# A change to a kernel

A Trainium2 kernel in Tile for eight cores. Each change is traced through the code before it is run; then its result is given, and at the end why.

## The reference

~~~python
import jax, jax.numpy as jnp
from jax import lax
import numpy as np
D_MODEL = 1024
BATCH = 1
SEQ = 1024
DEPTH = 1
N_HEADS = 8
HEAD_DIM = 64
ATTN_WIDTH = N_HEADS * HEAD_DIM
IDX_HEADS = 8
IDX_DIM = 64
TOPK_MAX = 256
Q_BLOCK = 64
POOL_WIDTH = D_MODEL - ATTN_WIDTH
POOL_WINDOWS = (2, 4, 8, 16)
N_POOL_GROUPS = len(POOL_WINDOWS)
POOL_GROUP_DIM = POOL_WIDTH // N_POOL_GROUPS
D_FF = -(-8 * D_MODEL // (3 * 256)) * 256
ROPE_THETA = 10000.0
LN_EPS = 1e-5
ALPHA = (2.0 * DEPTH) ** 0.25
BETA = (8.0 * DEPTH) ** -0.25
N_MOD = 6
IN_SPLITS = (ATTN_WIDTH, ATTN_WIDTH, ATTN_WIDTH, POOL_WIDTH,
             IDX_HEADS * IDX_DIM, IDX_DIM, IDX_HEADS)
W_IN_COLS = sum(IN_SPLITS)
kernel_name = "hymba_dsa_pool_deepnorm_adaln"
def layer_norm(x, g, b):
    xf = x.astype(jnp.float32)
    mu = jnp.mean(xf, axis=-1, keepdims=True)
    var = jnp.mean(jnp.square(xf - mu), axis=-1, keepdims=True)
    y = (xf - mu) * lax.rsqrt(var + LN_EPS)
    return (y * g.astype(jnp.float32) + b.astype(jnp.float32)).astype(x.dtype)
def rope(x, pos):
    d = x.shape[-1]
    inv_freq = ROPE_THETA ** (-jnp.arange(0, d, 2, dtype=jnp.float32) / d)
    ang = pos[:, None] * inv_freq[None, :]
    cos = jnp.cos(ang)[None, :, None, :]
    sin = jnp.sin(ang)[None, :, None, :]
    xf = x.astype(jnp.float32)
    x1, x2 = jnp.split(xf, 2, axis=-1)
    out = jnp.concatenate([x1 * cos - x2 * sin, x2 * cos + x1 * sin], axis=-1)
    return out.astype(x.dtype)
def dsa_sparse_attention(q, k, v, iq, ik, iw):
    B, S = q.shape[0], q.shape[1]
    k_sel = min(TOPK_MAX, S // 4)
    nblk = S // Q_BLOCK
    pos_k = jnp.arange(S)
    ik_f = ik.astype(jnp.float32)
    def to_blocks(a):
        return a.reshape((B, nblk, Q_BLOCK) + a.shape[2:]).swapaxes(0, 1)
    def one_block(args):
        qb, iqb, iwb, t0 = args
        pos_q = t0 + jnp.arange(Q_BLOCK)
        causal = pos_k[None, :] <= pos_q[:, None]
        logits = jnp.einsum('bqhd,bsd->bqhs', iqb.astype(jnp.float32), ik_f) * (IDX_DIM ** -0.5)
        w = iwb.astype(jnp.float32) * (IDX_HEADS ** -0.5)
        score = jnp.einsum('bqh,bqhs->bqs', w, jax.nn.relu(logits))
        score = jnp.where(causal[None], score, -jnp.inf)
        _, idx = lax.top_k(score, k_sel)
        kg = jax.vmap(lambda kb, ib: kb[ib])(k, idx)
        vg = jax.vmap(lambda vb, ib: vb[ib])(v, idx)
        valid = idx <= pos_q[None, :, None]
        s = jnp.einsum('bqhd,bqkhd->bhqk', qb.astype(jnp.float32),
                       kg.astype(jnp.float32)) * (HEAD_DIM ** -0.5)
        s = jnp.where(valid[:, None], s, -jnp.inf)
        p = jax.nn.softmax(s, axis=-1)
        o = jnp.einsum('bhqk,bqkhd->bqhd', p, vg.astype(jnp.float32))
        return o.astype(q.dtype)
    starts = jnp.arange(nblk, dtype=jnp.int32) * Q_BLOCK
    out = lax.map(one_block, (to_blocks(q), to_blocks(iq), to_blocks(iw), starts))
    return out.swapaxes(0, 1).reshape(B, S, N_HEADS * HEAD_DIM)
def causal_multiscale_pool(u):
    B, S = u.shape[0], u.shape[1]
    ug = u.reshape(B, S, N_POOL_GROUPS, POOL_GROUP_DIM).astype(jnp.float32)
    cs = jnp.concatenate([jnp.zeros((B, 1, N_POOL_GROUPS, POOL_GROUP_DIM), jnp.float32),
                          jnp.cumsum(ug, axis=1)], axis=1)
    t = jnp.arange(S)
    outs = []
    for g, win in enumerate(POOL_WINDOWS):
        start = jnp.maximum(t + 1 - win, 0)
        sums = cs[:, t + 1, g] - cs[:, start, g]
        cnt = (t + 1 - start).astype(jnp.float32)
        outs.append(sums / cnt[None, :, None])
    pooled = jnp.stack(outs, axis=2)
    return (pooled - ug).astype(u.dtype)
def hybrid_mixer(h, w_in, w_pool, pool_scale, w_o):
    B, S = h.shape[0], h.shape[1]
    proj = h @ w_in
    offs = list(np.cumsum(IN_SPLITS)[:-1])
    q, k, v, u, iq, ik, iw = jnp.split(proj, offs, axis=-1)
    pos = jnp.arange(S, dtype=jnp.float32)
    q = rope(q.reshape(B, S, N_HEADS, HEAD_DIM), pos)
    k = rope(k.reshape(B, S, N_HEADS, HEAD_DIM), pos)
    v = v.reshape(B, S, N_HEADS, HEAD_DIM)
    iq = rope(iq.reshape(B, S, IDX_HEADS, IDX_DIM), pos)
    ik = rope(ik[:, :, None, :], pos)[:, :, 0, :]
    attn = dsa_sparse_attention(q, k, v, iq, ik, iw)
    pooled = causal_multiscale_pool(u)
    pool_out = jnp.einsum('bsgc,gcd->bsgd', pooled, w_pool).reshape(B, S, POOL_WIDTH) * pool_scale
    return jnp.concatenate([attn, pool_out], axis=-1) @ w_o
def swiglu(h, w_gate, w_up, w_down):
    return (jax.nn.silu(h @ w_gate) * (h @ w_up)) @ w_down
def setup_float32(seed: int = 0) -> dict:
    key = jax.random.key(0)
    ks = jax.random.split(key, 16)
    f32 = jnp.float32
    x = jax.random.normal(ks[0], (BATCH, SEQ, D_MODEL), f32)
    c = jax.random.normal(ks[1], (BATCH, D_MODEL), f32)
    w_mod = jax.random.normal(ks[2], (DEPTH, D_MODEL, N_MOD * D_MODEL), f32) * (0.5 * D_MODEL ** -0.5)
    b_mod = 0.02 * jax.random.normal(ks[3], (DEPTH, N_MOD * D_MODEL), f32)
    col_scale = np.concatenate([
        np.full(ATTN_WIDTH, 1.0), np.full(ATTN_WIDTH, 1.0),
        np.full(ATTN_WIDTH, BETA), np.full(POOL_WIDTH, BETA),
        np.full(IDX_HEADS * IDX_DIM, 1.0), np.full(IDX_DIM, 1.0), np.full(IDX_HEADS, 1.0)
    ]).astype(np.float32) * (D_MODEL ** -0.5)
    w_in = jax.random.normal(ks[4], (DEPTH, D_MODEL, W_IN_COLS), f32) * jnp.asarray(col_scale)
    w_pool = jax.random.normal(ks[5], (DEPTH, N_POOL_GROUPS, POOL_GROUP_DIM, POOL_GROUP_DIM), f32) * (POOL_GROUP_DIM ** -0.5)
    pool_scale = 1.0 + 0.1 * jax.random.normal(ks[6], (DEPTH, POOL_WIDTH), f32)
    w_o = jax.random.normal(ks[7], (DEPTH, D_MODEL, D_MODEL), f32) * (BETA * D_MODEL ** -0.5)
    ln1_g = 1.0 + 0.02 * jax.random.normal(ks[8], (DEPTH, D_MODEL), f32)
    ln1_b = 0.02 * jax.random.normal(ks[9], (DEPTH, D_MODEL), f32)
    w_gate = jax.random.normal(ks[10], (DEPTH, D_MODEL, D_FF), f32) * (D_MODEL ** -0.5)
    w_up = jax.random.normal(ks[11], (DEPTH, D_MODEL, D_FF), f32) * (BETA * D_MODEL ** -0.5)
    w_down = jax.random.normal(ks[12], (DEPTH, D_FF, D_MODEL), f32) * (BETA * D_FF ** -0.5)
    ln2_g = 1.0 + 0.02 * jax.random.normal(ks[13], (DEPTH, D_MODEL), f32)
    ln2_b = 0.02 * jax.random.normal(ks[14], (DEPTH, D_MODEL), f32)
    return {"x": x, "c": c, "w_mod": w_mod, "b_mod": b_mod, "w_in": w_in,
            "w_pool": w_pool, "pool_scale": pool_scale, "w_o": w_o,
            "ln1_g": ln1_g, "ln1_b": ln1_b, "w_gate": w_gate, "w_up": w_up,
            "w_down": w_down, "ln2_g": ln2_g, "ln2_b": ln2_b}
def reference_float32(x, c, w_mod, b_mod, w_in, w_pool, pool_scale, w_o,
              ln1_g, ln1_b, w_gate, w_up, w_down, ln2_g, ln2_b):
    for l in range(DEPTH):
        mod = jax.nn.silu(c) @ w_mod[l] + b_mod[l]
        shift1, scale1, gate1, shift2, scale2, gate2 = [m[:, None, :] for m in jnp.split(mod, N_MOD, axis=-1)]
        h = x * (1.0 + scale1) + shift1
        mix = hybrid_mixer(h, w_in[l], w_pool[l], pool_scale[l], w_o[l])
        x = layer_norm(ALPHA * x + gate1 * mix, ln1_g[l], ln1_b[l])
        h = x * (1.0 + scale2) + shift2
        ffn = swiglu(h, w_gate[l], w_up[l], w_down[l])
        x = layer_norm(ALPHA * x + gate2 * ffn, ln2_g[l], ln2_b[l])
    return x
_drawn_inputs = setup_float32
def setup_float32(seed=0):
    import zlib
    import numpy as np
    out = dict(_drawn_inputs(seed))
    spreads = {}
    factors = {'b_mod': 8.0,
     'pool_scale': 8.0,
     'ln1_g': 8.841,
     'ln1_b': 8.357,
     'ln2_g': 7.54,
     'ln2_b': 7.87}
    for name, (base, spread) in spreads.items():
        noise = np.random.default_rng([zlib.crc32(name.encode()), seed]).standard_normal(out[name].shape)
        drawn = base * np.exp(spread * noise) if base else spread * noise
        out[name] = __import__('jax').numpy.asarray(drawn.astype(out[name].dtype))
    for name, factor in factors.items():
        out[name] = (out[name] * factor).astype(out[name].dtype)
    return out
def setup_inputs():
    return {k: jnp.asarray(v).astype(jnp.bfloat16) for k, v in setup_float32(0).items()}
def reference(**inputs):
    out = reference_float32(**{k: v.astype(jnp.float32) for k, v in inputs.items()})
    return jax.tree.map(lambda v: v.astype(jnp.bfloat16), out)
~~~

## The kernel

This version passes the check below. Parts that the changes do not touch are left out, as marked.

~~~python
import numpy as np
import ml_dtypes
import concourse.bass as bass
from concourse import mybir
from concourse.libnrt import PhysicalAddress, get_dma_mask_from_physical, logical_to_physical_core_id
from concourse.kernels.custom_comms.operand import DstId, remote_transfer
from statistics import NormalDist
from contextlib import ExitStack, contextmanager
BF = mybir.dt.bfloat16
F32 = mybir.dt.float32
I16 = mybir.dt.int16
I32 = mybir.dt.int32
A = mybir.AluOpType
AF = mybir.ActivationFunctionType
AX = mybir.AxisListType
ET = mybir.EngineType
RG = [list(range(8))]
ALPHA = 2.0 ** 0.25
EPS = 1e-5
WINS = (2, 4, 8, 16)
BW = 8192
NIT = 8
def input_shard_spec():
    return {}
def _tables():
# ... lines 26 to 32 left out
    for r in range(8):
# ... lines 34 to 43 left out
        pool[r, :, 0, :] *= np.tile((tok[:, None] // 128 == tok[None, :] // 128), (1, 4))
# ... lines 45 to 55 left out
    rot = np.zeros((128, 128), np.float32)
    for m in range(128):
        b, d = m // 64 * 64, m % 64
        if d < 32:
            rot[b + d + 32, m] = -1.0
        else:
            rot[b + d - 32, m] = 1.0
    ident = np.zeros((128, 2, 128), np.float32)
    ident[:, 0] = np.eye(128)
    ident[:, 1] = rot
    i24 = np.tile(np.arange(1, 25, dtype=np.float32)[None, None], (8, 128, 1))
    return (pool.astype(bf), cap.astype(bf), csT.astype(bf), ident.astype(bf),
            np.concatenate([row, i24], 2).astype(np.float32))
def kernel(tc, ins, outs):
# ... lines 70 to 80 left out
    la = nc.scalar.dma_start
    mm = nc.tensor.matmul
    V, S, G = nc.vector, nc.scalar, nc.gpsimd
    st = ExitStack()
    with st:
        P = st.enter_context(tc.sbuf_pool(name="P", bufs=1))
        ps = st.enter_context(tc.psum_pool(name="ps", bufs=1))
        st.enter_context(tc.manual_schedule(engines={ET.PE, ET.Activation, ET.DVE, ET.Pool, ET.SP}))
        def bank(shape=(128, 512), dt=F32):
            return ps.tile(list(shape), dt, name="mm", tag="mm", bufs=5)
        def w8(name, shape):
            return P.tile(list(shape), BF, name=name, tag="W8", bufs=9)
        def t_(name, shape, dt=BF, **kw):
            return P.tile(list(shape), dt, name=name, **kw)
        cT = t_("cT", [128, 8])
        la(out=cT[:], in_=ins["c"][0].rearrange("(k p) -> p k", p=128))
        ident = t_("ident", [128, 2, 128])
        w_ia = t_("w_ia", [128, 8, 584], tag="wia", bufs=1)
        for k in range(2):
            la(out=w_ia[:, k, :], in_=win_d[:, k, 2048:2632])
        la(out=ident[:], in_=T_id[:, :, :])
        pid = nc.sync.partition_id()
        def wm_tile(n):
            return P.tile([128, 8, 256], BF, name=n, tag="wm", bufs=2)
        brow = t_("brow", [1, 3, 256])
        hb = pid % 2
        goff = pid * 256 + 2048 + (pid // 4) * 2048
        def ld_mod(t, i, off):
            for k in range(0, 8, 2):
                ld(out=t[:, k:k + 2, :], in_=wmod_d[:, k:k + 2, bass.ds(off, 256)])
            ld(out=brow[:, i, :], in_=ins["b_mod"][0:1, bass.ds(off, 256)])
        def ld_win(t, c0, n=512):
            for k in range(8):
                ld(out=t[:, k, :], in_=win_d[:, k, c0:c0 + n])
        wmA = wm_tile("wmA")
        ld_mod(wmA, 0, pid * 256)
        x_own = t_("x_own", [128, 1024])
        xj = x_d.rearrange("(j q) d -> j q d", q=128)
        for k in range(2):
            ld(out=x_own[:, 512 * k:512 * k + 512], in_=xj[:, bass.ds(pid * 16, 16), 512 * k:512 * k + 512])
        cs = t_("cs", [128, 2, 128])
        for k in range(2, 8):
            ld(out=w_ia[:, k, :], in_=win_d[:, k, 2048:2632])
        ld(out=cs[:], in_=T_cs[bass.ds(pid, 1), :, :, :].rearrange("o p a b -> (o p) a b"))
        w_k, w_v, w_q, w_u = [w8(n, (128, 8, 512)) for n in ("w_k", "w_v", "w_q", "w_u")]
        ld_win(w_k, 512)
        rowt = t_("rowt", [128, 29], F32)
        ld(out=rowt[:], in_=T_row[bass.ds(pid, 1), :, :].rearrange("o p a -> (o p) a"))
        cap = t_("cap", [128, 1024], tag="e6", bufs=1)
        wmG = wm_tile("wmG")
        ld_mod(wmG, 1, goff)
        for k in range(2):
            ld(out=cap[:, 512 * k:512 * k + 512], in_=T_cap[bass.ds(pid, 1), :, 512 * k:512 * k + 512].rearrange("o p a -> (o p) a"))
        ld_win(w_q, 0)
        wo = t_("wo", [128, 8, 1024])
        wo_d = ins["w_o"][0].rearrange("(k p) n -> p k n", p=128)
        def ld_wo(ks):
            for k in ks:
                for s in range(2):
                    ld(out=wo[:, k, 512 * s:512 * s + 512], in_=wo_d[:, k, 512 * s:512 * s + 512])
        x_prev = t_("x_prev", [128, 1024], tag="e2", bufs=1)
        xo = x_d[112:1008, :].rearrange("(j q) d -> j q d", q=128)
        ptab = t_("ptab", [128, 2, 512], tag="e3", bufs=1)
        for k in range(2):
            c = slice(512 * k, 512 * k + 512)
            ld(out=x_prev[0:16, c], in_=x_d[bass.ds(((pid + 7) % 8) * 16, 16), c])
            ld(out=x_prev[16:128, c], in_=xo[:, bass.ds(pid * 16, 16), c])
            ld(out=ptab[:, k, :], in_=T_pool[bass.ds(pid, 1), :, k, :].rearrange("o p b -> (o p) b"))
        ld_win(w_v, 1024)
        wpool = t_("wpool", [128, 4, 128])
        psc = t_("psc", [128, 4])
        gTb = t_("gTb", [128, 2, 8])
        gb = t_("gb", [128, 4, 1024])
        wmB = wm_tile("wmB")
        ld_mod(wmB, 2, pid * 256 + 3072)
        ld(out=psc[:], in_=ins["pool_scale"][0].rearrange("(g d) -> d g", d=128))
        ld_win(w_u, 1536)
        ld(out=wpool[:], in_=ins["w_pool"][0].rearrange("g c d -> c g d"))
        ld_wo((4, 5, 6, 7, 0, 1, 2, 3))
        for i, n in enumerate(("ln1_g", "ln1_b")):
            ld(out=gTb[:, i, :], in_=ins[n][0].rearrange("(k p) -> p k", p=128))
        kA = w8("kA", (128, 8, 4, 128))
        hp = w8("hp", (128, 8, 512))
        wgd = ins["w_gate"][0].rearrange("(k p) n -> p k n", p=128)
        wud = ins["w_up"][0].rearrange("(k p) n -> p k n", p=128)
        wdd = ins["w_down"][0].rearrange("(m p) n -> p m n", p=128)
        NT = (4, 4, 3)
        wg, wu, wd = [], [], []
        def ld_ffn():
            for i, n in enumerate(NT):
                wg.append(w8(f"wg{i}", (128, 8, 128 * n)))
                wu.append(w8(f"wu{i}", (128, 8, 128 * n)))
                for t, d in ((wg[i], wgd), (wu[i], wud)):
                    for k in range(8):
                        ld(out=t[:, k, :], in_=d[:, k, bass.ds(hb * 1408 + 512 * i, 128 * n)])
                if i == 0:
                    for e, nm in enumerate(("ln1_g", "ln1_b")):
                        ld(out=gb[:, e, :], in_=ins[nm][0:1, :].broadcast_to([128, 1024]))
            for i, n in enumerate(NT):
                wd.append(w8(f"wd{i}", (128, n, 1024)))
                for m in range(n):
                    for s in range(2):
                        ld(out=wd[i][:, m, 512 * s:512 * s + 512], in_=wdd[:, bass.ds(hb * 11 + 4 * i + m, 1), 512 * s:512 * s + 512].rearrange("p o n -> p (o n)"))
            for i, n in enumerate(("ln2_g", "ln2_b")):
                ld(out=gb[:, 2 + i, :], in_=ins[n][0:1, :].broadcast_to([128, 1024]))
        @contextmanager
        def gather(dst, src, pat, **sizes):
            with tc.collective(replica_groups=RG, shared_outs=[dst], sems=1) as cc:
                (rs,) = cc.sems
                n = cc.remote_dma_broadcast_einops(dst, src, remote_sem=rs, repeat=pat, sizes=sizes or None)
                yield
                cc.wait_inc(rs, n, acquire=[dst])
        def allgather(dst, src, pat, **sizes):
            with gather(dst, src, pat, **sizes):
                pass
        epst = t_("epst", [128, 1], F32)
        G.memset(epst[:], EPS / ALPHA ** 2)
        zw = t_("zw", [128, 512], tag="rl", bufs=4)
        G.memset(zw[:], 0.0)
        hp5 = t_("hp5", [128, 1], F32)
# ... lines 201 to 207 left out
        ridx = t_("ridx", [128, 1024], F32)
# ... lines 209 to 214 left out
        pT = P.tile([128, 8, 8, 128], BF, name="pT", tag="big16")
# ... lines 216 to 222 left out
        S.activation(out=sc[:, 0, :], in_=cT[:], func=AF.Exp, scale=-1.0)
        V.tensor_scalar(out=sc[:, 1, :], in0=sc[:, 0, :], scalar1=1.0, scalar2=None, op0=A.add)
        V.reciprocal(out=sc[:, 2, :], in_=sc[:, 1, :])
        V.tensor_tensor(out=scb[:], in0=sc[:, 2, :], in1=cT[:], op=A.mult)
        scbb = t_("scbb", [128, 8, 128])
        def warm(n):
            pz = bank()
            for _ in range(n):
                mm(pz[:], lhsT=zw[:, 0:128], rhs=zw[:], start=True, stop=True)
        def mod_cols(w, i, dst, ev):
            pm = bank()
            mod_mm(w, i, pm)
            mine = t_(f"mine{i}", [128, 2], F32)
            ev(mine[:], pm[:, 0:2])
            allgather(dst[:], mine[:], "R p f -> S p R f")
        def mod_mm(w, i, pm):
            for c in range(2):
                for k in range(8):
                    mm(pm[:, c:c + 1], lhsT=w[:, k, 128 * c:128 * c + 128], rhs=scb[:, k:k + 1], start=k == 0, stop=False)
                mm(pm[:, c:c + 1], lhsT=brow[:, i, 128 * c:128 * c + 128], rhs=one1[:, 0:1], start=False, stop=True)
# ... lines 243 to 248 left out
        ptr = [ps.tile([128, 1024], BF, name="ptr", tag="tr"), bank((128, 1024), BF)]
# ... lines 250 to 254 left out
        V.tensor_scalar(out=s1p[:], in0=mT[:, 8:16], scalar1=1.0, scalar2=None, op0=A.add)
# ... lines 256 to 260 left out
        for k in range(0, 8, 2):
            V.tensor_copy(ikw[:, k:k + 2, :, :], w_ia[:, k:k + 2, 512:576].unsqueeze(2).broadcast_to([128, 2, 2, 64]))
        def proj(wf, ntile, nm):
            pq = bank()
            for m in range(ntile):
                for k in range(8):
                    mm(pq[:, 128 * m:128 * m + 128], lhsT=wf(k, m), rhs=hT[:, k, :], start=k == 0, stop=k == 7)
            n = 128 * ntile
            raw = t_(nm + "_raw", [128, ntile, 128], tag="raw", bufs=2)
            S.copy(raw[:].rearrange("p m t -> p (m t)"), pq[:, :n])
            return raw
        def rot(raw, ntile):
            pr = bank()
            mm(pr[:, :128 * ntile], lhsT=ident[:, 1, :], rhs=raw[:].rearrange("p m t -> p (m t)"), start=True, stop=True)
            return pr[:, :128 * ntile].rearrange("p (m t) -> p m t", t=128)
        def combine(E, raw, pr, ntile, nm, dst):
            t1 = t_(nm + "_t1", [128, ntile, 128], tag="rt1", bufs=2)
            t2 = t_(nm + "_t2", [128, ntile, 128], tag="rt2", bufs=2)
            E.tensor_tensor(out=t1[:], in0=raw[:], in1=cs[:, 0:1, :].broadcast_to([128, ntile, 128]), op=A.mult)
            E.tensor_tensor(out=t2[:], in0=pr, in1=cs[:, 1:2, :].broadcast_to([128, ntile, 128]), op=A.mult)
            E.tensor_tensor(out=dst[:], in0=t1[:], in1=t2[:], op=A.add)
# ... lines 282 to 284 left out
        def iq_tiles(ms):
            for m in ms:
                for k in range(8):
                    mm(pqi2[m // 2][:, 128 * (m % 2):128 * (m % 2) + 128], lhsT=w_ia[:, k, 128 * m:128 * m + 128], rhs=hT[:, k, :], start=k == 0, stop=k == 7)
# ... lines 289 to 296 left out
        def iq_copy(c):
            S.copy(iq_raw[:, 2 * c:2 * c + 2, :].rearrange("p m t -> p (m t)"), pqi2[c][:])
        def iq_finish(c):
            m0 = 2 * c
            pr = bank((128, 256))
            mm(pr[:], lhsT=ident[:, 1, :], rhs=iq_raw[:, m0:m0 + 2, :].rearrange("p m t -> p (m t)"), start=True, stop=True)
            t1 = t_(f"iqt1{c}", [128, 2, 128], tag="rt1", bufs=2)
            t2 = t_(f"iqt2{c}", [128, 2, 128], tag="rt2", bufs=2)
            V.tensor_tensor(out=t1[:], in0=iq_raw[:, m0:m0 + 2, :], in1=cs[:, 0:1, :].broadcast_to([128, 2, 128]), op=A.mult)
            V.tensor_tensor(out=t2[:], in0=pr[:].rearrange("p (m t) -> p m t", t=128), in1=cs[:, 1:2, :].broadcast_to([128, 2, 128]), op=A.mult)
            for a in range(2):
                p = slice(64 * a, 64 * a + 64)
                V.tensor_tensor(out=iqv[p, m0:m0 + 2, a, :], in0=t1[p, :, :], in1=t2[p, :, :], op=A.add)
            for a in range(2):
                p = slice(64 * a, 64 * a + 64)
                S.copy(iqB[p, m0:m0 + 2, 64 * a:64 * a + 64], iqv[p, m0:m0 + 2, a, 64:128])
        pw = bank()
        iw = t_("iw", [128, 8], F32)
        iwL = t_("iwL", [64, 8], F32)
# ... lines 316 to 325 left out
        V.tensor_scalar(out=iw[:], in0=pw[:, 0:8], scalar1=1.0 / (8.0 * 8.0 ** 0.5), scalar2=None, op0=A.mult)
        V.tensor_scalar(out=iwL[:], in0=pw[0:64, 8:16], scalar1=1.0 / (8.0 * 8.0 ** 0.5), scalar2=None, op0=A.mult)
        def diag(E, h):
            E.tensor_scalar(out=dg[:, h, :], in0=ident[:, 0, :], scalar1=iw[:, h:h + 1], scalar2=None, op0=A.mult)
        def diagB(E, m):
            E.tensor_scalar(out=dgB[0:64, m, 64:128], in0=ident[0:64, 0, 0:64], scalar1=iwL[:, 2 * m:2 * m + 1], scalar2=None, op0=A.mult)
            E.tensor_scalar(out=dgB[64:128, m, 64:128], in0=ident[64:128, 0, 64:128], scalar1=iw[64:128, 2 * m + 1:2 * m + 2], scalar2=None, op0=A.mult)
        for h in range(3):
            diag(V, h)
        for h in range(3, 8):
            diag(G, h)
        for m in range(4):
            diagB(G, m)
        kT = t_("kT", [128, 4, 128])
        iq_finish(1)
        sc0 = ps.tile([128, 512], F32, name="sc0", tag="big", bufs=2)
        sc1 = ps.tile([128, 512], F32, name="sc1", tag="big", bufs=2)
        ikV = ikA[:].rearrange("p r (j i) -> p j r i", i=16)
        tk = t_("tk", [128, 48], F32)
        c1 = lambda i: tk[:, i:i + 1]
        bst = t_("bst", [128, 8], F32)
        rls = {}
        seq = [(0, h) for h in range(8)] + [(1, m) for m in range(4)]
        def qk(n):
            s, h = seq[n]
            pl = bank()
            mm(pl[:], lhsT=(iqB if s else iqZ)[:, h, :], rhs=ikV[:, 4 * s:4 * s + 4, :, :], start=True, stop=True)
            rl = t_("rl", [128, 512], tag="rl", bufs=4)
            if n % 2 == 0 or n == 11:
                S.activation(out=rl[:], in_=pl[:], func=AF.Relu)
            else:
                V.tensor_scalar(out=rl[:], in0=pl[:], scalar1=0.0, scalar2=None, op0=A.max)
            rls[n] = rl
        def acc(n):
            s, h = seq[n]
            mm((sc1 if s else sc0)[:], lhsT=(dgB if s else dg)[:, h, :], rhs=rls[n][:], start=h == 0, stop=h == (3 if s else 7))
        def gate_rows():
            pg = bank()
            for k in range(8):
                mm(pg[:, 0:256], lhsT=scbb[:, k, :], rhs=wmG[:, k, :], start=k == 0, stop=False)
            mm(pg[:, 0:256], lhsT=one1[:], rhs=brow[:, 1, :], start=False, stop=True)
            S.mul(gm[:], pg[:, 0:256], 1.0 / ALPHA)
        gm = t_("gm", [128, 256])
        gates = t_("gates", [128, 8, 256])
        gv = gates[:].rearrange("p r c -> p (r c)")
        kAr = t_("kAr", [128, 4, 8, 128])
        kV = kA[:].rearrange("p r m (j i) -> p m j r i", i=16)
        qT = t_("qT", [128, 4, 128])
        LAG = 3
        def score_steps(r):
            for n in r:
                qk(n)
                if n >= LAG:
                    acc(n - LAG)
                if n == 2:
                    yield
                if n == 10:
                    V.tensor_reduce(out=c1(0), in_=sc0[:], axis=AX.X, op=A.max, apply_absolute_value=True)
                    V.bn_stats(out=bst[:, 0:6], in_=sc0[:])
                    V.bn_aggr(out=tk[:, 2:4], in_=bst[:, 0:6])
                    V.tensor_scalar(out=c1(0), in0=c1(0), scalar1=1e-30, scalar2=None, op0=A.max)
        for _ in score_steps(range(4)):
            k_raw = proj(lambda k, m: w_k[:, k, 128 * m:128 * m + 128], 4, "k")
        list(score_steps(range(4, 5)))
        k_pr = rot(k_raw, 4)
        k_prs = t_("k_prs", [128, 4, 128], tag="prs", bufs=1)
        S.copy(k_prs[:], k_pr)
        combine(G, k_raw, k_prs[:], 4, "k", kT)
        with gather(kA[:], kT[:], "R p m t -> S p R m t"):
            list(score_steps(range(5, 12)))
            for n in range(12 - LAG, 12):
                acc(n)
            G.tensor_tensor(out=c1(9), in0=c1(3), in1=hp5[:], op=A.pow)
            q_raw = proj(lambda k, m: w_q[:, k, 128 * m:128 * m + 128], 4, "q")
            gate_rows()
            q_pr = rot(q_raw, 4)
            q_prs = t_("q_prs", [128, 4, 128], tag="prs", bufs=1)
            S.copy(q_prs[:], q_pr)
            V.tensor_reduce(out=c1(1), in_=sc1[:], axis=AX.X, op=A.max, apply_absolute_value=True)
            V.scalar_tensor_tensor(out=c1(5), in0=c1(1), scalar=c1(0), in1=rowt[:, 4:5], op0=A.max, op1=A.mult)
            V.reciprocal(out=c1(6), in_=c1(5))
            u = t_("u", [128, 1024], I16)
            cand = t_("cand", [128, 12], F32)
            cnt = t_("cnt", [128, 12], F32)
            gs = t_("gs", [128, 12], F32)
            g16 = t_("g16", [128, 1], I16)
            for a, z in enumerate((sc0, sc1)):
                c = slice(512 * a, 512 * a + 512)
                V.scalar_tensor_tensor(out=u[:, c], in0=z[:], scalar=c1(6), in1=cap[:, c], op0=A.mult, op1=A.min)
            G.tensor_scalar(out=c1(10), in0=c1(9), scalar1=rowt[:, 0:1], scalar2=c1(2), op0=A.mult, op1=A.add)
            G.tensor_scalar(out=c1(11), in0=c1(10), scalar1=c1(6), scalar2=-32000.0 + BW / 2, op0=A.mult, op1=A.max)
            G.tensor_scalar(out=g16[:], in0=c1(11), scalar1=32000.0 - BW / 2, scalar2=None, op0=A.min)
            G.tensor_copy(cand[:, 0:1], g16[:])
            G.tensor_scalar(out=c1(12), in0=cand[:, 0:1], scalar1=-BW / 2, scalar2=rowt[:, 1:2], op0=A.add, op1=A.mult)
            G.tensor_scalar(out=c1(34), in0=c1(12), scalar1=rowt[:, 2:3], scalar2=-1024.0, op0=A.add, op1=A.mult)
            combine(G, q_raw, q_prs[:], 4, "q", qT)
        with gather(gates[:], gm[:], "R p f -> S p R f"):
            ww = t_("ww", [128, 1024], F32, tag="f4", bufs=2)
            S.activation(out=ww[:], in_=u[:], func=AF.Relu, scale=1024.0, bias=c1(34))
            for j in range(8):
                G.tensor_copy(kAr[:, :, j, :].rearrange("p m (r i) -> p m r i", i=16), kV[:, :, j, :, :])
                if j == 2:
                    G.tensor_tensor(out=ww[:], in0=ww[:], in1=ridx[:], op=A.add)
        def expo(j):
            nq = 128 - 16 * j
            for g in range(2):
                pl = bank()
                for hh in range(4):
                    o = 64 * g
                    mm(pl[:, hh * nq:(hh + 1) * nq], lhsT=kAr[o:o + 64, hh, j, :], rhs=qT[o:o + 64, hh, 16 * j:128], start=True, stop=True)
                S.activation(out=pT[:, j, 4 * g:4 * g + 4, 16 * j:128], in_=pl[:, 0:4 * nq].rearrange("p (h t) -> p h t", h=4), func=AF.Exp, scale=0.125)
        def pooled(k):
            pp = bank()
            mm(pp[:], lhsT=x_own[:, 128 * k:128 * k + 128], rhs=ptab[:, 0, :], start=True, stop=False)
            mm(pp[:], lhsT=x_prev[:, 128 * k:128 * k + 128], rhs=ptab[:, 1, :], start=False, stop=True)
            S.activation(out=hp[:, k, :], in_=pp[:], func=AF.Copy, scale=s1p[:, k:k + 1])
        modB = t_("modB", [128, 8, 2], F32)
        mineB = t_("mine2", [128, 2], F32)
        def mod_b():
            pm = bank()
            mod_mm(wmB, 2, pm)
            S.copy(mineB[:], pm[:, 0:2])
        for j in range(8):
            pooled(j)
            if j == 4:
                mod_b()
            if j == 5:
                pv_ = ps.tile([128, 512], F32, name="pv", tag="big", bufs=2)
                for k in range(8):
                    mm(pv_[:], lhsT=hT[:, k, :], rhs=w_v[:, k, :], start=k == 0, stop=k == 7)
        S.copy(vn[:, :, 0:64], pv_[:].rearrange("p (h d) -> p h d", h=8))
        def scale_wo(E, ks):
            for k in ks:
                E.tensor_tensor(out=wo[:, k, :], in0=wo[:, k, :], in1=gv[:, 0:1024], op=A.mult)
        with gather(vA[:].rearrange("p j h d -> p j (h d)"), vn[:].rearrange("p h d -> p (h d)"), "R (j i) c -> S (R i) j c", j=8, i=16):
            pass
        scale_wo(G, (0,))
        with gather(modB[:], mineB[:], "R p f -> S p R f"):
            scale_wo(G, (1,))
        pgc = ps.tile([128, 8, 128], BF, name="pgc", tag="tr")
        for k in range(8):
            nc.tensor.transpose(pgc[:, k, :], gv[:, 128 * k:128 * k + 128], ident[:, 0, :])
        puT = t_("puT", [128, 4, 128], tag="rl", bufs=4)
        pscf = t_("pscf", [128, 4], F32)
        catT = t_("catT", [128, 8, 128], tag="e7", bufs=1)
        mixP = t_("mixP", [128, 8, 128], tag="e5", bufs=1)
        def mix_pool(c):
            pmx = bank()
            for b in range(4):
                nb_ = 4 * c + b
                for m in (4, 5, 6, 7):
                    mm(pmx[:, 128 * b:128 * b + 128], lhsT=wo[:, m, 128 * nb_:128 * nb_ + 128], rhs=catT[:, m, :], start=m == 4, stop=m == 7)
            for b in range(4):
                nb_ = 4 * c + b
                S.activation(out=mixP[:, nb_, :], in_=pmx[:, 128 * b:128 * b + 128], func=AF.Copy, scale=gcol[:, nb_:nb_ + 1])
        pu = ps.tile([128, 512], F32, name="pu", tag="big", bufs=2)
        def pool_u(gs_):
            for g in gs_:
                for k in range(8):
                    mm(pu[:, 128 * g:128 * g + 128], lhsT=w_u[:, k, 128 * g:128 * g + 128], rhs=hp[:, k, 128 * g:128 * g + 128], start=k == 0, stop=k == 7)
# ... lines 486 to 489 left out
        pool_u((2, 3))
        S.copy(puT[:].rearrange("p g t -> p (g t)"), pu[:])
        expo(3)
        po = bank()
        for g in range(4):
            mm(po[:, 128 * g:128 * g + 128], lhsT=wpool[:, g, :], rhs=puT[:, g, :], start=True, stop=True)
        gcol = t_("gcol", [128, 8], F32)
        S.copy(gcol[:], pgc[:, :, 0])
        S.copy(pscf[:], psc[:])
        for g in range(4):
            S.activation(out=catT[:, 4 + g, :], in_=po[:, 128 * g:128 * g + 128], func=AF.Copy, scale=pscf[:, g:g + 1])
# ... lines 501 to 510 left out
        V.scalar_tensor_tensor(out=gs[:, 0:NIT], in0=cnt[:, 0:NIT], scalar=255.5, in1=cnt[:, 0:NIT], op0=A.is_lt, op1=A.mult)
        zc = t_("zc", [128, 1024], F32, tag="f4", bufs=2)
        V.scalar_tensor_tensor(out=zc[:], in0=u[:], scalar=hi, in1=ww[:], op0=A.is_lt, op1=A.mult)
        V.tensor_reduce(out=c1(14), in_=gs[:, 0:NIT], axis=AX.X, op=A.max)
        V.tensor_scalar(out=c1(15), in0=c1(14), scalar1=-1.0, scalar2=256.0, op0=A.mult, op1=A.add)
# ... lines 516 to 520 left out
        V.tensor_reduce(out=c1(35), in_=cd[:].rearrange("p (f k) -> p f k", k=8)[:, :, 7], axis=AX.X, op=A.max)
# ... lines 522 to 525 left out
        V.scalar_tensor_tensor(out=cd[:, 0:24], in0=rowt[:, 5:29], scalar=c1(15), in1=top[:], op0=A.is_equal, op1=A.mult, accum_out=c1(32))
        V.scalar_tensor_tensor(out=c1(33), in0=c1(32), scalar=rowt[:, 1:2], in1=rowt[:, 3:4], op0=A.mult, op1=A.add)
# ... lines 528 to 531 left out
        pm_ = [ps.tile([128, 512], BF, name="pm_", tag="tr"), bank((128, 512), BF)]
# ... lines 533 to 540 left out
        for j in range(8):
            nq = 128 - 16 * j
            V.tensor_tensor(out=pT[:, j, :, 16 * j:128], in0=pT[:, j, :, 16 * j:128], in1=mT_[:, j:j + 1, 16 * j:128].broadcast_to([128, 8, nq]), op=A.mult)
            if j == 0:
                pa = [bank((128, 4, 65)) for _ in range(2)]
            for h in range(8):
                mm(pa[h // 4][:, h % 4, :], lhsT=pT[:, j, 4 * (h % 2) + h // 2, :], rhs=vA[:, j, h, :], start=j == 0 and h % 4 == 0, stop=j == 7 and h % 4 == 3)
            if j == 1:
                mix_pool(1)
        scale_wo(V, (2, 3))
        V.scalar_tensor_tensor(out=c1(36), in0=c1(35), scalar=rowt[:, 1:2], in1=c1(33), op0=A.mult, op1=A.is_le)
        V.scalar_tensor_tensor(out=good[:, 8:9], in0=c1(33), scalar=1025.0, in1=c1(36), op0=A.is_ge, op1=A.mult)
        z1 = [ps.tile([128, 512], F32, name=f"z1{a}", tag="big", bufs=2) for a in range(2)]
        def z1_rest(ss=range(2)):
            for s in ss:
                mm(z1[s][:], lhsT=ident[:, 0, :], rhs=x_own[:, 512 * s:512 * s + 512], start=True, stop=False)
                for b in range(4):
                    mm(z1[s][:, 128 * b:128 * b + 128], lhsT=mixP[:, 4 * s + b, :], rhs=ident[:, 0, :], start=False, stop=False)
        z1_rest((0,))
        rs = t_("rs", [128, 8], F32)
        at = t_("at", [128, 8, 64], tag="rl", bufs=4)
        atf = at[:].rearrange("p h d -> p (h d)")
        pc = [ps.tile([128, 256], BF, name="pc", tag="tr"), bank((128, 256), BF)]
        for g in range(2):
            V.reciprocal(out=rs[:, 4 * g:4 * g + 4], in_=pa[g][:, :, 64])
        for g in range(2):
            V.tensor_tensor(out=at[:, 4 * g:4 * g + 4, :], in0=pa[g][:, :, 0:64], in1=rs[:, 4 * g:4 * g + 4].unsqueeze(2).broadcast_to([128, 4, 64]), op=A.mult)
            for m in (2 * g, 2 * g + 1):
                nc.tensor.transpose(pc[g][:, 128 * (m % 2):128 * (m % 2) + 128], atf[:, 128 * m:128 * m + 128], ident[:, 0, :])
            (V.tensor_copy if g else S.copy)(catT[:, 2 * g:2 * g + 2, :].rearrange("p m t -> p (m t)"), pc[g][:])
        z1_rest((1,))
        G.tensor_scalar(out=gdf[:, 0:8], in0=rs[:], scalar1=1e-30, scalar2=1e25, op0=A.max, op1=A.min)
        G.tensor_tensor(out=gdf[:, 0:8], in0=gdf[:, 0:8], in1=rs[:], op=A.subtract)
        G.tensor_scalar(out=good[:, 0:8], in0=gdf[:, 0:8], scalar1=0.0, scalar2=None, op0=A.is_equal)
        mB = modB[:].rearrange("p r c -> p (r c)")
        gT = t_("gT", [128, 2, 8], F32)
        g2p = t_("g2p", [128, 8], F32)
        b2p = t_("b2p", [128, 8], F32)
        sp2 = t_("sp2", [128, 8], F32)
        G.tensor_copy(gT[:], gTb[:])
        G.tensor_scalar(out=sp2[:], in0=mB[:, 8:16], scalar1=1.0, scalar2=None, op0=A.add)
        G.tensor_tensor(out=g2p[:], in0=gT[:, 0, :], in1=sp2[:], op=A.mult)
        G.tensor_tensor(out=b2p[:], in0=gT[:, 1, :], in1=sp2[:], op=A.mult)
        G.tensor_tensor(out=b2p[:], in0=b2p[:], in1=mB[:, 0:8], op=A.add)
        def project(ms):
            for s in range(2):
                for m in ms:
                    mm(z1[s][:], lhsT=catT[:, m, :], rhs=wo[:, m, 512 * s:512 * s + 512], start=False, stop=m == 3)
        pf = bank()
        mm(pf[0:1, 0:9], lhsT=one9[:], rhs=good[:, 0:9], start=True, stop=True)
        project((0, 1, 2, 3))
        fl = t_("fl", [1, 2], F32)
        fli = t_("fli", [1, 1], I32)
        V.tensor_reduce(out=fl[:, 0:1], in_=pf[0:1, 0:9], axis=AX.X, op=A.add)
        V.tensor_scalar(out=fli[:], in0=fl[:, 0:1], scalar1=128.0 * 9 - 0.5, scalar2=None, op0=A.is_lt)
        class Stats:
            def __init__(self, z, nm):
                self.z = z
                self.bs = t_(nm + "bs", [128, len(z), 6], F32)
                self.mv = t_(nm + "mv", [128, 4], F32)
                self.mu, self.rstd = self.mv[:, 0:1], self.mv[:, 3:4]
            def moments(self):
                for s, t in enumerate(self.z):
                    V.bn_stats(out=self.bs[:, s, :], in_=t)
                V.bn_aggr(out=self.mv[:, 0:2], in_=self.bs[:])
            def root(self):
                S.activation(out=self.mv[:, 2:3], in_=self.mv[:, 1:2], func=AF.Sqrt, bias=epst[:])
                V.reciprocal(out=self.rstd, in_=self.mv[:, 2:3])
# ... lines 609 to 612 left out
        with tc.If(bad > 0):
            lo, cd, ct, nd = c1(40), c1(41), c1(42), c1(43)
            def bisect(src, need, bits):
                for b in bits:
                    V.tensor_scalar(out=cd, in0=lo, scalar1=2.0 ** b, scalar2=None, op0=A.add)
                    V.tensor_scalar(out=junk[:], in0=src, scalar1=cd, scalar2=0.0, op0=A.is_ge, op1=A.add, accum_out=ct)
                    V.tensor_scalar(out=ct, in0=ct, scalar1=need, scalar2=2.0 ** b, op0=A.is_ge, op1=A.mult)
                    V.tensor_tensor(out=lo, in0=lo, in1=ct, op=A.add)
# ... lines 621 to 631 left out
            for h in range(8):
# ... lines 633 to 640 left out
                pj = ps.tile([128, 1024], BF, name="pj", tag="tr")
# ... lines 642 to 649 left out
            pj = ps.tile([128, 1024], BF, name="pj", tag="tr")
# ... lines 651 to 657 left out
        S.activation(out=dummy[:], in_=hp5[:], func=AF.Sqrt)
# ... lines 659 to 661 left out
        V.scalar_tensor_tensor(out=nb[:], in0=mu, scalar=-1.0, in1=rstd, op0=A.mult, op1=A.mult)
# ... lines 663 to 668 left out
        pn = [ps.tile([128, 256], BF, name="pn", tag="tr")] + [bank((128, 256), BF) for _ in range(3)]
# ... lines 670 to 679 left out
        S.activation(out=dummy[:], in_=hp5[:], func=AF.Silu)
# ... lines 681 to 683 left out
        al = P.tile([128, 4, 8, 256], BF, name="al", tag="big16")
        r1f = t_("r1f", [128, 1024], F32, tag="f4", bufs=2)
        r1 = t_("r1", [128, 1024], tag="e6", bufs=1)
        def route(arm, q):
            me = arm.logical
            base = me - me % 8
            src = arm.pa.phys
            dst = logical_to_physical_core_id(base + q, arm.node_id_4, trn_type="TRN2")
            m = get_dma_mask_from_physical(src, dst) if src != dst else 0xffff
            l = [e for e in range(16) if m >> e & 1][:8]
            assert len(l) == 8
            p = PhysicalAddress.from_phys(dst)
            return DstId(rid=p.rid, pnc=p.pnc), sum(1 << e for e in l)
        with tc.collective(replica_groups=RG, shared_outs=[h2P[:], part_t[:], al[:]], sems=8) as cc:
            hand = cc.remote_sem_update_broadcast(cc.sems[7]).ins
            def to_peer(src, dst, sem):
                for arm in tc.SwitchCoreId([ET.Pool]):
                    d, mask = route(arm, (arm.logical % 8) ^ 1)
                    cc.remote_dma_fused([remote_transfer(dst_ids=[d], dma_engine_mask=mask, remote_sem=sem.sem, src=src, dst=dst)])
            to_peer(h2T[:], h2P[:], cc.sems[0])
            hids = t_("hids", [128, 2, 11, 128], tag="wia", bufs=1)
            def gate_up(who, i):
                h2 = (h2T, h2P)[who]
                hid = hids[:, who, :, :]
                n = NT[i]
                pgt = bank()
                put = bank()
                if who == 0 and i == 0:
                    for k in (0, 4, 1, 5, 2, 6, 3, 7):
# ... lines 713 to 721 left out
                sg = t_("sg", [128, 512], tag="raw", bufs=2)
                S.activation(out=sg[:, 0:128 * n], in_=pgt[:, 0:128 * n], func=AF.Silu)
                V.tensor_tensor(out=hid[:, 4 * i:4 * i + n, :].rearrange("p m t -> p (m t)"), in0=put[:, 0:128 * n], in1=sg[:, 0:128 * n], op=A.mult)
                if who == 0 and i == 0:
                    for s in range(2):
                        c = slice(512 * s, 512 * s + 512)
                        V.scalar_tensor_tensor(out=r1f[:, c], in0=z1[s][:], scalar=mu, in1=gb[:, 0, c], op0=A.subtract, op1=A.mult)
                        V.scalar_tensor_tensor(out=r1f[:, c], in0=r1f[:, c], scalar=rstd, in1=gb[:, 1, c], op0=A.mult, op1=A.add)
                for d in {(0, 1): (0,), (1, 1): (1,), (1, 2): (2,)}.get((who, i), ()):
                    V.tensor_tensor(out=wd[d][:], in0=wd[d][:], in1=gv[:, 1024:2048].unsqueeze(1).broadcast_to([128, NT[d], 1024]), op=A.mult)
            for who, i in ((0, 0), (1, 0), (0, 1), (1, 1), (1, 2), (0, 2)):
                if (who, i) == (1, 0):
                    cc.wait_inc(cc.sems[0], 8, acquire=[h2P[:]])
                gate_up(who, i)
            S.activation(out=dummy[:], in_=hp5[:], func=AF.Sqrt)
            hid0, hid1 = hids[:, 0, :, :], hids[:, 1, :, :]
            for s in range(2):
                pp = bank()
                for m in range(11):
                    mm(pp[:], lhsT=hid1[:, m, :], rhs=wd[m // 4][:, m % 4, 512 * s:512 * s + 512], start=m == 0, stop=m == 10)
                mypart = t_(f"mypart{s}", [128, 512], tag="rl", bufs=4)
                S.copy(mypart[:], pp[:])
                to_peer(mypart[:], part[s], cc.sems[1 if s == 0 else 6])
            z2 = [ps.tile([128, 512], F32, name=f"z2{a}", tag="big", bufs=2) for a in range(2)]
            z2[1] = z2[1][:, 0:256]
            z2 = [z2[0][:], z2[1], bank((128, 256))[:]]
            zq2 = [z2[0][:, 0:256], z2[0][:, 256:512], z2[1], z2[2]]
            for s in range(2):
                cc.wait_inc(cc.sems[1 if s == 0 else 6], 8, acquire=[part[s]])
                c = slice(512 * s, 512 * s + 512)
                V.tensor_tensor(out=r1[:, c], in0=r1f[:, c], in1=part[s], op=A.add)
            for z, o in zip(z2, (0, 512, 768)):
                c = slice(o, o + z.shape[1])
                for m in range(11):
                    mm(z, lhsT=hid0[:, m, :], rhs=wd[m // 4][:, m % 4, c], start=m == 0, stop=False)
                mm(z, lhsT=ident[:, 0, :], rhs=r1[:, c], start=False, stop=True)
            l2 = Stats(z2, "l2")
            l2.moments()
# ... lines 760 to 772 left out
                def arrived(q):
                    cc.wait_inc(cc.sems[2 + q], 56, acquire=[al[:, q, :, :]])
                    ld(out=od[16:128, :, 256 * q:256 * q + 256], in_=al[16:128, q, :, :])
# ... lines 776 to 787 left out
~~~

## The check

Each version is built for the chip and then run in the instruction-level simulator with its race detector on. The run must end, and the outputs must be finite and agree with the reference within bounds. A version can fail by a data race, a semaphore race, a deadlock, NaN or inf, wrong values, a read of memory that it has not written, or a refusal by the build. The simulator fills memory that was never written with NaN and refuses most reads of bytes that still belong to an earlier tile. Tile gives a tile its slot at its first write; tiles of one tag take their slots in the order in which the code first writes them, while other ready work may be reordered; a deadlock over slots is found when the kernel is built.

## Change 1, to the kernel above

~~~diff
--- before.py
+++ after.py
@@ -89,7 +89,7 @@
         def bank(shape=(128, 512), dt=F32):
             return ps.tile(list(shape), dt, name="mm", tag="mm", bufs=5)
         def w8(name, shape):
-            return P.tile(list(shape), BF, name=name, tag="W8", bufs=9)
+            return P.tile(list(shape), BF, name=name, tag="W8", bufs=8)
         def t_(name, shape, dt=BF, **kw):
             return P.tile(list(shape), dt, name=name, **kw)
         cT = t_("cT", [128, 8])
@@ -129,6 +129,8 @@
         cap = t_("cap", [128, 1024], tag="e6", bufs=1)
         wmG = wm_tile("wmG")
         ld_mod(wmG, 1, goff)
+        wmB = wm_tile("wmB")
+        ld_mod(wmB, 2, pid * 256 + 3072)
         for k in range(2):
             ld(out=cap[:, 512 * k:512 * k + 512], in_=T_cap[bass.ds(pid, 1), :, 512 * k:512 * k + 512].rearrange("o p a -> (o p) a"))
         ld_win(w_q, 0)
@@ -151,15 +153,13 @@
         psc = t_("psc", [128, 4])
         gTb = t_("gTb", [128, 2, 8])
         gb = t_("gb", [128, 4, 1024])
-        wmB = wm_tile("wmB")
-        ld_mod(wmB, 2, pid * 256 + 3072)
         ld(out=psc[:], in_=ins["pool_scale"][0].rearrange("(g d) -> d g", d=128))
         ld_win(w_u, 1536)
         ld(out=wpool[:], in_=ins["w_pool"][0].rearrange("g c d -> c g d"))
         ld_wo((4, 5, 6, 7, 0, 1, 2, 3))
         for i, n in enumerate(("ln1_g", "ln1_b")):
             ld(out=gTb[:, i, :], in_=ins[n][0].rearrange("(k p) -> p k", p=128))
-        kA = w8("kA", (128, 8, 4, 128))
+        kG = t_("kG", [128, 8, 772])
         hp = w8("hp", (128, 8, 512))
         wgd = ins["w_gate"][0].rearrange("(k p) n -> p k n", p=128)
         wud = ins["w_up"][0].rearrange("(k p) n -> p k n", p=128)
@@ -336,7 +336,7 @@
             diag(G, h)
         for m in range(4):
             diagB(G, m)
-        kT = t_("kT", [128, 4, 128])
+        kT = t_("kT", [128, 772])
         iq_finish(1)
         sc0 = ps.tile([128, 512], F32, name="sc0", tag="big", bufs=2)
         sc1 = ps.tile([128, 512], F32, name="sc1", tag="big", bufs=2)
@@ -364,43 +364,36 @@
             for k in range(8):
                 mm(pg[:, 0:256], lhsT=scbb[:, k, :], rhs=wmG[:, k, :], start=k == 0, stop=False)
             mm(pg[:, 0:256], lhsT=one1[:], rhs=brow[:, 1, :], start=False, stop=True)
-            S.mul(gm[:], pg[:, 0:256], 1.0 / ALPHA)
-        gm = t_("gm", [128, 256])
-        gates = t_("gates", [128, 8, 256])
-        gv = gates[:].rearrange("p r c -> p (r c)")
+            S.mul(kT[:, 512:768], pg[:, 0:256], 1.0 / ALPHA)
+        def mod_b():
+            pm = bank()
+            mod_mm(wmB, 2, pm)
+            S.copy(kT[:, 768:772].bitcast(F32), pm[:, 0:2])
         kAr = t_("kAr", [128, 4, 8, 128])
-        kV = kA[:].rearrange("p r m (j i) -> p m j r i", i=16)
+        kV = kG[:, :, 0:512].rearrange("p r (m j i) -> p m j r i", m=4, i=16)
         qT = t_("qT", [128, 4, 128])
         LAG = 3
-        def score_steps(r):
-            for n in r:
+        def scores():
+            for n in range(12):
                 qk(n)
                 if n >= LAG:
                     acc(n - LAG)
-                if n == 2:
-                    yield
                 if n == 10:
                     V.tensor_reduce(out=c1(0), in_=sc0[:], axis=AX.X, op=A.max, apply_absolute_value=True)
                     V.bn_stats(out=bst[:, 0:6], in_=sc0[:])
                     V.bn_aggr(out=tk[:, 2:4], in_=bst[:, 0:6])
                     V.tensor_scalar(out=c1(0), in0=c1(0), scalar1=1e-30, scalar2=None, op0=A.max)
-        for _ in score_steps(range(4)):
-            k_raw = proj(lambda k, m: w_k[:, k, 128 * m:128 * m + 128], 4, "k")
-        list(score_steps(range(4, 5)))
+        scores()
+        for n in range(12 - LAG, 12):
+            acc(n)
+        G.tensor_tensor(out=c1(9), in0=c1(3), in1=hp5[:], op=A.pow)
+        k_raw = proj(lambda k, m: w_k[:, k, 128 * m:128 * m + 128], 4, "k")
+        gate_rows()
         k_pr = rot(k_raw, 4)
         k_prs = t_("k_prs", [128, 4, 128], tag="prs", bufs=1)
         S.copy(k_prs[:], k_pr)
-        combine(G, k_raw, k_prs[:], 4, "k", kT)
-        with gather(kA[:], kT[:], "R p m t -> S p R m t"):
-            list(score_steps(range(5, 12)))
-            for n in range(12 - LAG, 12):
-                acc(n)
-            G.tensor_tensor(out=c1(9), in0=c1(3), in1=hp5[:], op=A.pow)
-            q_raw = proj(lambda k, m: w_q[:, k, 128 * m:128 * m + 128], 4, "q")
-            gate_rows()
-            q_pr = rot(q_raw, 4)
-            q_prs = t_("q_prs", [128, 4, 128], tag="prs", bufs=1)
-            S.copy(q_prs[:], q_pr)
+        mod_b()
+        if True:
             V.tensor_reduce(out=c1(1), in_=sc1[:], axis=AX.X, op=A.max, apply_absolute_value=True)
             V.scalar_tensor_tensor(out=c1(5), in0=c1(1), scalar=c1(0), in1=rowt[:, 4:5], op0=A.max, op1=A.mult)
             V.reciprocal(out=c1(6), in_=c1(5))
@@ -418,14 +411,16 @@
             G.tensor_copy(cand[:, 0:1], g16[:])
             G.tensor_scalar(out=c1(12), in0=cand[:, 0:1], scalar1=-BW / 2, scalar2=rowt[:, 1:2], op0=A.add, op1=A.mult)
             G.tensor_scalar(out=c1(34), in0=c1(12), scalar1=rowt[:, 2:3], scalar2=-1024.0, op0=A.add, op1=A.mult)
+            combine(G, k_raw, k_prs[:], 4, "k", kT[:, 0:512].rearrange("p (m t) -> p m t", t=128))
+        with gather(kG[:], kT[:], "R p f -> S p R f"):
+            q_raw = proj(lambda k, m: w_q[:, k, 128 * m:128 * m + 128], 4, "q")
+            q_pr = rot(q_raw, 4)
+            q_prs = t_("q_prs", [128, 4, 128], tag="prs", bufs=1)
+            S.copy(q_prs[:], q_pr)
             combine(G, q_raw, q_prs[:], 4, "q", qT)
-        with gather(gates[:], gm[:], "R p f -> S p R f"):
             ww = t_("ww", [128, 1024], F32, tag="f4", bufs=2)
             S.activation(out=ww[:], in_=u[:], func=AF.Relu, scale=1024.0, bias=c1(34))
-            for j in range(8):
-                G.tensor_copy(kAr[:, :, j, :].rearrange("p m (r i) -> p m r i", i=16), kV[:, :, j, :, :])
-                if j == 2:
-                    G.tensor_tensor(out=ww[:], in0=ww[:], in1=ridx[:], op=A.add)
+            G.tensor_tensor(out=ww[:], in0=ww[:], in1=ridx[:], op=A.add)
         def expo(j):
             nq = 128 - 16 * j
             for g in range(2):
@@ -439,16 +434,8 @@
             mm(pp[:], lhsT=x_own[:, 128 * k:128 * k + 128], rhs=ptab[:, 0, :], start=True, stop=False)
             mm(pp[:], lhsT=x_prev[:, 128 * k:128 * k + 128], rhs=ptab[:, 1, :], start=False, stop=True)
             S.activation(out=hp[:, k, :], in_=pp[:], func=AF.Copy, scale=s1p[:, k:k + 1])
-        modB = t_("modB", [128, 8, 2], F32)
-        mineB = t_("mine2", [128, 2], F32)
-        def mod_b():
-            pm = bank()
-            mod_mm(wmB, 2, pm)
-            S.copy(mineB[:], pm[:, 0:2])
         for j in range(8):
             pooled(j)
-            if j == 4:
-                mod_b()
             if j == 5:
                 pv_ = ps.tile([128, 512], F32, name="pv", tag="big", bufs=2)
                 for k in range(8):
@@ -456,15 +443,15 @@
         S.copy(vn[:, :, 0:64], pv_[:].rearrange("p (h d) -> p h d", h=8))
         def scale_wo(E, ks):
             for k in ks:
-                E.tensor_tensor(out=wo[:, k, :], in0=wo[:, k, :], in1=gv[:, 0:1024], op=A.mult)
+                wok = wo[:, k, :].rearrange("p (r c) -> p r c", c=256)
+                E.tensor_tensor(out=wok, in0=wok, in1=kG[:, 0:4, 512:768], op=A.mult)
         with gather(vA[:].rearrange("p j h d -> p j (h d)"), vn[:].rearrange("p h d -> p (h d)"), "R (j i) c -> S (R i) j c", j=8, i=16):
-            pass
-        scale_wo(G, (0,))
-        with gather(modB[:], mineB[:], "R p f -> S p R f"):
-            scale_wo(G, (1,))
+            for j in range(8):
+                G.tensor_copy(kAr[:, :, j, :].rearrange("p m (r i) -> p m r i", i=16), kV[:, :, j, :, :])
+        scale_wo(G, (0, 1))
         pgc = ps.tile([128, 8, 128], BF, name="pgc", tag="tr")
         for k in range(8):
-            nc.tensor.transpose(pgc[:, k, :], gv[:, 128 * k:128 * k + 128], ident[:, 0, :])
+            nc.tensor.transpose(pgc[:, k, :], kG[:, k // 2, 512 + 128 * (k % 2):640 + 128 * (k % 2)], ident[:, 0, :])
         puT = t_("puT", [128, 4, 128], tag="rl", bufs=4)
         pscf = t_("pscf", [128, 4], F32)
         catT = t_("catT", [128, 8, 128], tag="e7", bufs=1)
@@ -572,7 +559,9 @@
         G.tensor_scalar(out=gdf[:, 0:8], in0=rs[:], scalar1=1e-30, scalar2=1e25, op0=A.max, op1=A.min)
         G.tensor_tensor(out=gdf[:, 0:8], in0=gdf[:, 0:8], in1=rs[:], op=A.subtract)
         G.tensor_scalar(out=good[:, 0:8], in0=gdf[:, 0:8], scalar1=0.0, scalar2=None, op0=A.is_equal)
-        mB = modB[:].rearrange("p r c -> p (r c)")
+        mBt = t_("mBt", [128, 8, 2], F32)
+        mB = mBt[:].rearrange("p r c -> p (r c)")
+        G.tensor_copy(mBt[:], kG[:, :, 768:772].bitcast(F32))
         gT = t_("gT", [128, 2, 8], F32)
         g2p = t_("g2p", [128, 8], F32)
         b2p = t_("b2p", [128, 8], F32)
@@ -728,7 +717,8 @@
                         V.scalar_tensor_tensor(out=r1f[:, c], in0=z1[s][:], scalar=mu, in1=gb[:, 0, c], op0=A.subtract, op1=A.mult)
                         V.scalar_tensor_tensor(out=r1f[:, c], in0=r1f[:, c], scalar=rstd, in1=gb[:, 1, c], op0=A.mult, op1=A.add)
                 for d in {(0, 1): (0,), (1, 1): (1,), (1, 2): (2,)}.get((who, i), ()):
-                    V.tensor_tensor(out=wd[d][:], in0=wd[d][:], in1=gv[:, 1024:2048].unsqueeze(1).broadcast_to([128, NT[d], 1024]), op=A.mult)
+                    wdv = wd[d][:].rearrange("p n (r c) -> p n r c", c=256)
+                    V.tensor_tensor(out=wdv, in0=wdv, in1=kG[:, 4:8, 512:768].unsqueeze(1).broadcast_to([128, NT[d], 4, 256]), op=A.mult)
             for who, i in ((0, 0), (1, 0), (0, 1), (1, 1), (1, 2), (0, 2)):
                 if (who, i) == (1, 0):
                     cc.wait_inc(cc.sems[0], 8, acquire=[h2P[:]])
~~~

### Trace

1. The hunks, in order.
   - `w8` goes from `bufs=9` to `bufs=8` (tag "W8").
   - `wmB` and its loads move ahead of `cap` and `w_q` (tag "wm", 2 slots).
   - `kA` leaves "W8"; `kG` [128, 8, 772] becomes a tile of its own.
   - `kT` grows to [128, 772].
   - The gate row goes to `kT[:, 512:768]`, and the second modulation goes as fp32 bits to `kT[:, 768:772]`. `gm`, `gates`, `modB` and `mineB` go.
   - `scores()` runs whole before the k projection. Three gathers become one.
   - The `kAr` copies move into the `vA` gather.
   - `scale_wo`, the `pgc` transposes, `mB` and the `wd` scaling read `kG`.

2. "W8", by first write. The weight loads give w_k, w_q, w_v, w_u in SP order. Then came `kA` (its gather), `hp` (at `pooled(0)`), and from `ld_ffn` wg0, wu0, wg1, wu1, wg2, wu2, wd0, wd1, wd2: 15 tiles. With 9 slots, tiles 1 to 9 (through wg1) are fresh. Then wu1, wg2, wu2, wd0, wd1, wd2 need six releases, and w_k, w_q, w_v, w_u, kA, hp are exactly six tiles that die in the attention half. So 9 slots held all nine FFN tiles at once.

3. The new count is 14 tiles in 8 slots. Fresh are w_k, w_q, w_v, w_u, hp, wg0, wu0, wg1. wu1, wg2, wu2 and wd0 take the four projection slots, and wd1 takes `hp`'s. wd2 is the ninth FFN tile and only eight slots exist. Its slot must come from an FFN tile, the earliest being wg0, read by `gate_up(0, 0)` and `gate_up(1, 0)`. The dependency on gate_up is new: wd2's load now waits for PE work deep in the FFN.

4. Is that wait a cycle? Taken alone, gate_up (0,0) and (1,0) need wg0, wu0 and the exchanged h2, not wd2. wd2 is first read by the scaling at (1, 2), after (1, 0). A bare stream of five engines could satisfy this. The loads queued behind wd2 in `ld_ffn` are `gb[:, 2 + i, :]` of ln2, needed only at the end.

5. What lies between the call of `ld_ffn` and gate_up? The call is in a line left out. For the 9-slot version the order of step 2 forces it after `hp`'s first write: with the FFN loads first, `hp` would need a slot from tiles that are read only later. A candidate place exists on either side of `with tc.If(bad > 0):`. The function issues the gate, up and down weights, and the six releases of step 2 all fall before that `If`: `hp` is last read in `pool_u((2, 3))`, and `kA` by the `kAr` copies. The 9 slots fit prefetching all of it before the `If`.

6. If the call precedes the `If`, the order is as follows. `manual_schedule` lists SP, so SP keeps its written order: wd2's load, then the `If` if SP takes part. The `If` is scheduled as one discrete unit. PE's gate_up comes after the `If` in PE's order (the branch body itself uses PSUM tiles `pj`). Then wd2's load waits for wg0's release, the release waits for gate_up, gate_up waits for the `If` unit, and a unit that includes SP waits for the wd2 load. That closes a cycle over slots. It opens only if the unit excludes SP, or if `ld_ffn` is called after it; the lines are not printed. This remains a strong suspicion, with the capacity shortage certain.

7. "wm": wmA, wmG, wmB in 2 slots. wmB's load stalls SP until `mod_mm` has read wmA. That needs wmA, `brow[:, 0]` and `scb` from `cT`, all loaded earlier. `brow[:, 2]` is a different region. SP is only delayed.

8. Score loop by hand: at n=0 to 2 only `qk` runs; at n=3 `acc(0)`; at n=11 `acc(8)`; then acc 9 to 11. "rl" has 4 slots, one of them held by `zw` for `warm`: rl n needs `acc(n-3)`, issued at step n behind the matmul of `qk(n)`, and that `acc` does not need rl n. `scores` no longer contains `yield`, so the plain call executes it. Statistics at n=10 need `acc(7)`, the last into sc0, issued just before. That closes.

9. PSUM "mm", 5 slots: k projection, gate rows, rot, mod_b take a bank each, and each is evacuated by ScalarE in the same order (`S.copy` raw, `S.mul`, `S.copy(k_prs[:], …)`, `S.copy` mod). rot needs only raw. No cycle there. `k_prs` and `q_prs` share one slot; the `q_prs` copy waits for `combine(G, k_raw, …)`, which depends on nothing ScalarE does later.

10. kT is complete before the gather: 512:768 by `S.mul`, 768:772 by `S.copy`, 0:512 by `combine`. `dst[:]` on the 3-D view has shape [128, 4, 128], equal to t1. The fp32 view starts at byte 1536, and in `kG` rows step 1544 bytes; both are multiples of 4.

11. Does carrying fp32 bits in a bf16 tile matter? A copy of bytes preserves them. A low half-word read as bf16 can look like NaN, about 1 in 256, so among 8×128×2 values some would. A finite check on a DMA's typed operand would trip; whether one exists is not shown. A lesser risk remains.

12. Indices: `kG[:, k // 2, 512 + 128 * (k % 2):…]` at k=0 is core 0 columns 0:128; k=3 is core 1, 128:256; k=7 is core 3, 128:256, equal to the old `gv` slices. `scale_wo` takes cores 0 to 3, wd scaling cores 4 to 7. For pid 4, `goff` is 1024+2048+2048 = 5120, the start of gate2.

13. The wd scaling reads in1 with three free dims (step 0, 772, 1). The Trainium skill's page "DVE: scalar operands, raw-bit mode, write accounting and state across instructions" gives this layout three 3-D patterns, and the partition count is separate on the SBUF page, so it fits.

14. `kV` keeps p m j r i from `(m j i)`, with r stepping 772. The copies sit after the `kG` gather's `wait_inc` and before `expo`. `mBt` is written before the `sp2` and `b2p` reads.

15. Space: -8192 (slot) +12352 (kG) -4096 (gates) -512 (gm) +520 (kT), plus padding: under 128 bytes net. Too small a growth to judge, as the total cannot be formed.

16. Weighing. The data paths hold together. The one hard shortage is nine FFN tiles in eight slots, which turns wd2's load into a wait on gate_up beyond the `If`. The 9-slot count, which fits six early releases exactly, makes an early `ld_ffn` call the likelier placement, and then the slot cycle is found at the build, ahead of any numerical effect. The forecast is a deadlock over "W8". It fails to happen if the `If` does not hold SP; the typed bits of step 11 are the next risk.

Verdict before the run: it deadlocks (chance of passing: 38 in 100).

### Result

The version produced NaN or inf.

~~~text
concourse.bass_interp.WorkerFailure: Worker process crashed during simulation: 1 (exit code 1), 2 (exit code 1), 5 (exit code 1), 6 (exit code 1)
Worker 1 raised bass_rust.NonfiniteError: kT_437 has 5 nan elements, 0.00505990932642487%
(The other workers' errors are in this exception's `raised`, and on stderr.)
~~~

## Trying a fix

Step 11 found it: the 5 NaNs are half-words of worker 1's fp32 modulation, and 0.00505990932642487% is 5 of `kT`'s 128 × 772 = 98816 bf16 elements. The payload must be real bf16 values, so a rounded value and its remainder fill the same four columns.

~~~diff
--- before.py
+++ after.py
@@ -369,5 +369,6 @@
             pm = bank()
             mod_mm(wmB, 2, pm)
-            S.copy(kT[:, 768:772].bitcast(F32), pm[:, 0:2])
+            S.copy(kT[:, 768:770], pm[:, 0:2])
+            V.tensor_tensor(out=kT[:, 770:772], in0=pm[:, 0:2], in1=kT[:, 768:770], op=A.subtract)
         kAr = t_("kAr", [128, 4, 8, 128])
         kV = kG[:, :, 0:512].rearrange("p r (m j i) -> p m j r i", m=4, i=16)
@@ -562,5 +563,5 @@
         mBt = t_("mBt", [128, 8, 2], F32)
         mB = mBt[:].rearrange("p r c -> p (r c)")
-        G.tensor_copy(mBt[:], kG[:, :, 768:772].bitcast(F32))
+        G.tensor_tensor(out=mBt[:], in0=kG[:, :, 768:770], in1=kG[:, :, 770:772], op=A.add)
         gT = t_("gT", [128, 2, 8], F32)
         g2p = t_("g2p", [128, 8], F32)
~~~

Both pairs are finite bf16 numbers, and their fp32 sum restores the modulation to about 16 bits, far finer than the bf16 data around it. No tile grows. VectorE now waits in `mod_b` for a ScalarE copy that depends only on earlier work, so no cycle appears. The build already accepted the slots. What remains is a fault later in the merged gather or the FFN that the NaN stop hid. Chance of passing: 82 in 100.

The patched version passed the check.

The patched version passed, so the four columns now hold values that the finite check accepts in bf16; it was not run on a chip. The patch keeps the single gather, but it only quiets the check: the bytes that it replaces would have arrived intact on a chip. The payload had to be real bf16 values only because the tile and the gather's operand are bf16. It gives up the exact fp32 bits of the second modulation, and VectorE now waits in `mod_b` for the ScalarE copy. The two hunks ran together, so neither was tested alone.

## Why change 1 failed

The percentage in the message shows that the finite check counted `kT` in bf16 elements, the dtype of the tile and of the gather's operand `kT[:]`, so fp32 bits in it are judged half by half. A low half is made of mantissa bits, and 254 of 65536 patterns, 1 in 258, read as NaN. Before the change `mineB` and `modB` were F32 tiles with a gather of their own, so the same bits were read whole.

On a chip the gather would move the same bytes and `kG[:, :, 768:772].bitcast(F32)` would read back the original numbers, so only the checker objects.

The trace in hindsight. Step 11 held the cause but filed it as "A lesser risk remains", because a finite check on a typed operand was not shown. The stated check lists NaN or inf among its failures, and `t_("kT", [128, 772])` is BF by default, so 256 low halves per core on eight cores make a hit nearly certain. A near-certain event was ranked below a conditional one.

Steps 6 and 16 went wrong in forecasting a cycle over "W8": the build found none, though the printed lines do not show whether `ld_ffn` is called after the `If` or the `If` leaves SP out. The shortage in steps 2 and 3 is real, nine FFN tiles in eight slots, but it is only a wait: the patched version keeps `bufs=8` and passes.

The `wd` scaling of step 13 also stands unchanged in the patched version.

To carry over. When fp32 bits are packed into a bf16 tile to share one transfer, count the low halves and, if their bits are spread evenly, expect NaN patterns at about 1 in 258 wherever the simulator checks those bytes as bf16.
